# A change to a kernel

A Trainium2 kernel in raw Bass. Each change is traced through the code before it is run; then its result is given, and at the end why.

## The inputs

From the reference program:

~~~python
D_MODEL = 1024
BATCH = 1
SEQ = 256
DEPTH = 1
D_MIX = D_MODEL
HG_WIDTH = D_MIX // 2
HG_DK = 128
HG_DV = 128
HG_HEADS = HG_WIDTH // HG_DV
HG_CHUNK = 64
NSA_WIDTH = D_MIX - HG_WIDTH
NSA_DH = 64
NSA_HEADS = NSA_WIDTH // NSA_DH
NSA_KV_HEADS = 2
NSA_GROUP = NSA_HEADS // NSA_KV_HEADS
CMP_LEN = 32
CMP_STRIDE = 16
SLC_LEN = 64
SLC_TOPK = 16
WIN = 512
Q_BLOCK = 128
PLE_DIM = 256
PEER_HEADS = 8
PEER_NKEYS = 128
PEER_N = PEER_NKEYS * PEER_NKEYS
PEER_DKEY = 256
PEER_TOPK = 16
PEER_TOKEN_BLOCK = 128
EPS = 1e-6
KV_WIDTH = NSA_KV_HEADS * NSA_DH
SPLIT_SIZES = (HG_WIDTH, HG_WIDTH, HG_WIDTH, HG_WIDTH, NSA_WIDTH,
               KV_WIDTH, KV_WIDTH, KV_WIDTH, KV_WIDTH, KV_WIDTH, KV_WIDTH, 3 * NSA_HEADS)
SPLIT_POINTS = tuple(int(v) for v in np.cumsum(SPLIT_SIZES)[:-1])
D_IN = int(sum(SPLIT_SIZES))
DEPTH_2 = 2
SB_HEADS = 8
SB_HEAD_DIM = 64
SB_WIDTH = SB_HEADS * SB_HEAD_DIM
RET_HEADS = 4
RET_HEAD_DIM = 128
RET_WIDTH = RET_HEADS * RET_HEAD_DIM
def setup_inputs(seed=0):
    out = dict(first_inputs(seed))
    for name, value in second_inputs(seed + 1).items():
        if name != "x":
            out[name + "_2"] = value
    return out
def setup_inputs(seed=0):
    import zlib
    import numpy as np
    out = dict(_drawn_inputs(seed))
    spreads = {}
    factors = {'hg_lb_logits': 4.315,
     'hg_out_norm': 3.004,
     'nsa_q_norm': 2.741,
     'nsa_k_norm': 2.976,
     'ple_gate_norm': 8.0,
     'sb_q_gain_2': 8.0,
     'sb_k_gain_2': 8.0,
     'ret_out_gain_2': 7.243,
     'gla_b_alpha_2': 3.708,
     'gla_out_gain_2': 7.808,
     'ffn_norm_g_2': 3.412,
     'ffn_conv_b_2': 8.0}
    for name, (base, spread) in spreads.items():
        noise = np.random.default_rng([zlib.crc32(name.encode()), seed]).standard_normal(out[name].shape)
        drawn = base * np.exp(spread * noise) if base else spread * noise
        out[name] = __import__('jax').numpy.asarray(drawn.astype(out[name].dtype))
    for name, factor in factors.items():
        out[name] = (out[name] * factor).astype(out[name].dtype)
    return out
~~~

## The kernel

This version passes the check below. Parts that the changes do not touch are left out, as marked.

~~~python
from contextlib import ExitStack
import numpy as np
import concourse.bass as bass
from concourse import mybir
F32 = mybir.dt.float32
U32 = mybir.dt.uint32
F32R = mybir.dt.float32r
I32 = mybir.dt.int32
ALU = mybir.AluOpType
ACT = mybir.ActivationFunctionType
X = mybir.AxisListType.X
P = 128
T, D = 256, 1024
TT, KD = T // P, D // P
EPS = 1e-6
BIG = 1e30
CH = 64
NCH = T // CH
FIRST_STICKS, FIRST_STEP, STICK_EVERY = 16, 40, 17
HH, DK = 4, 128
HG_DV, GLA_DV = 128, 256
NH, NG, DH = 8, 2, 64
CMP_LEN, CMP_STRIDE = 32, 16
NCMP = (T - CMP_LEN) // CMP_STRIDE + 1
PH, NK, TOPK = 8, 128, 16
PAIRS = PH * TOPK
HPAIR = 2
UNITS = PH // HPAIR * TT
UROWS = HPAIR * TOPK
PAIR_UNITS = UNITS // TT
SK_ORDER = [0, 1, PAIR_UNITS, PAIR_UNITS + 1] + [c + PAIR_UNITS * tt for c in range(2, PAIR_UNITS) for tt in range(TT)]
GATHER_SLOTS = 8
VALUE_SLOTS = GATHER_SLOTS + 4
DIAGS = 8
EARLY_CASTS = {12: 0, 21: 1, 26: 2}
LATE_CAST = 2
EMBEDDING_TURN, EMBEDDING_AT = (1, 4), ((1, 14), (1, 18))
EMBEDDING_TURN_READ, EMBEDDING_READ = (1, 10), (1, 25)
GATE_STEPS = {2: (0, 0, 0), 5: (0, 0, 2), 8: (0, 0, 1), 11: (0, 1, 0), 14: (0, 1, 2), 17: (0, 1, 1),
# ... lines 40 to 48 stand in the diff
def rows_in_slot(u, b):
# ... lines 50 to 56 stand in the diff
FT = DFF // P
FCH = FT // 2
FHALF = 2048
FUNITS = 3 * FCH
HQ, HF, HI, HGT, NQ, NKC, NVC, NKS, NVS, NKW, NVW, NGATE, D_IN1 = (
    0, 512, 1024, 1536, 2048, 2560, 2688, 2816, 2944, 3072, 3200, 3328, 3352)
RING = 3
G_MIX, G_LB, FIRST_ROWS = 0, 8, 16
G_OUT1, G_PLE, G_MIX2, G_FFN2, G_OUT2, G_OUT3 = 16, 24, (32, 40), (48, 56), 64, 72
G_SBQ, G_SBK, G_NQ, G_KC, G_KS, G_KW, G_BAL, G_COLS = 80, 81, 82, 83, 84, 85, 86, 90
G_ROWS, G_ONE = G_COLS - FIRST_ROWS, G_OUT2
CW_ROWS = 4 * FT
C_COLS = {}
_at = 0
for _name, _n in (("ident", P), ("dist", TT * T), ("cbias", TT * NH * NCMP), ("cmask", TT * NCMP),
                  ("cos", TT * 64), ("sin", TT * 64), ("decay", HH * T), ("negstrict", P), ("negones", P),
                  ("sbmask", P), ("causal", CH), ("sel", NH * NCMP), ("blk", NH), ("iota", TOPK)):
    C_COLS[_name] = (_at, _at + _n)
    _at += _n
C_WIDTH = _at
SIDE = (0, 384)
SLOPES = [2.0 ** (-8.0 * (i + 1) / NH) for i in range(NH)]
def shape_constants():
    c = np.zeros((P, C_WIDTH), np.float32)
    def put(name, a):
        lo, hi = C_COLS[name]
        c[:a.shape[0], lo:hi] = a.reshape(a.shape[0], -1)
    p = np.arange(P)
    t = p[:, None] + P * np.arange(TT)[None, :]
    put("ident", np.eye(P))
    dist = (t[:, :, None] - np.arange(T)).astype(np.float64)
    put("dist", np.where(dist >= 0, dist, BIG))
    cend = np.arange(NCMP) * CMP_STRIDE + CMP_LEN - 1
    dc = (t[:, :, None] - cend).astype(np.float64)
    sl = np.asarray(SLOPES)[None, None, :, None]
    put("cbias", np.where(dc[:, :, None] >= 0, -sl * dc[:, :, None], -BIG * sl))
    put("cmask", (dc >= 0).astype(np.float32))
    inv = np.float32(10000.0) ** (-np.arange(64, dtype=np.float32) / np.float32(64))
    ang = (t[:, :, None].astype(np.float32) * inv).astype(np.float32)
    put("cos", np.cos(ang))
    put("sin", np.sin(ang))
    lg = np.log(1.0 - np.exp2(-5.0 - np.arange(HH)))
    d = np.arange(T)[None, :] - p[:, None]
    put("decay", np.where(d[:, None] >= 0, np.exp(lg[None, :, None] * np.maximum(d, 0)[:, None]), 0.0) * DK ** -0.5)
    put("negstrict", -(p[:, None] > p[None, :]).astype(np.float32))
    put("negones", -np.ones((P, P)))
    put("sbmask", (p[:, None] < p[None, :]).astype(np.float32))
    put("causal", ((p % CH)[:, None] <= np.arange(CH)[None, :]).astype(np.float32))
    hn = np.arange(NH * NCMP)
    put("sel", (np.arange(NCMP)[:, None] == (hn % NCMP)[None, :]).astype(np.float32))
    put("blk", ((hn // NCMP)[:, None] == np.arange(NH)[None, :]).astype(np.float32))
    put("iota", np.tile(np.arange(TOPK, dtype=np.float32), (P, 1)))
    return c
W_IN = (5, 6, 4, 0, 1, 2, 3)
def weight_chunks():
    out = [("w_in", c) for c in W_IN] + [("w_out", c) for c in range(2)]
    out += [("peer_wq", c) for c in range(4)] + [("ple_proj", 0)] + [("ple_gate_w", c) for c in range(2)]
    out += [("even_w_in", c) for c in range(7)] + [("even_w_out", c) for c in range(2)]
    out += [("up0", c) for c in range(FCH)] + [("down0", c) for c in range(FCH)]
    out += [("odd_w_in", c) for c in (6, 0, 1, 2, 3, 4, 5)] + [("odd_w_out", c) for c in range(2)]
    out += [("up1", c) for c in range(FCH)] + [("down1", c) for c in range(FCH)]
    return out
CHUNKS = weight_chunks()
CHUNK_AT = {}
for _i, (_n, _c) in enumerate(CHUNKS):
    CHUNK_AT.setdefault(_n, _i)
CONSTANTS_BEHIND = 5
BESIDE_RING = (CHUNK_AT["peer_wq"] + 2, CHUNK_AT["ple_proj"])
N_BESIDE = 4
def ring_plan():
    group, last, loads = [], [], []
    for i, (name, c) in enumerate(CHUNKS):
        if i in BESIDE_RING:
            group.append(None)
            continue
        second_half = name.startswith("down") and c % 2 == 1
        beside = second_half or i == CHUNK_AT["odd_w_in"]
        if not beside:
            last.append(i)
            loads.append(0)
# ... lines 137 to 139 left out
    return [(n % RING, side, sum(loads[n % RING:n + 1:RING]), last[n - RING] + 1 if n >= RING else 0) if entry else None
# ... lines 141 to 156 left out
PLAN = bank_plan()
# ... lines 158 to 174 left out
MIX_UNITS, MIX_HOME = split_plan()
# ... lines 176 to 178 left out
def scalar_casts(j):
    return sum(j_ not in VECTOR_CASTS for j_ in range(j + 1))
# ... lines 181 to 190 left out
TILE_BANK = {("out1", 0): 2, ("peer", 0): 2, ("out1", 1): 0, ("peer", 1): 2, ("ple", 0): 4, ("ple", 1): 4}
# ... lines 192 to 200 left out
def two_blocks(nc, a, consts, out):
    with ExitStack() as ctx:
# ... lines 203 to 218 left out
        with ExitStack() as outside_ffn:
            mixed, proj, arena, k2tok, state, wX = (outside_ffn.enter_context(nc.sbuf_tensor(*t, F32)) for t in (
# ... lines 221 to 260 left out
        routes = sb("routes", [P, UNITS * UROWS], U32)
        dots = sb("dots", [P, UNITS * UROWS])
        gatew = sb("gatew", [P, UNITS * UROWS])
# ... lines 264 to 289 left out
        v_slots = [mixed[:, 0, :], mixed[:, 1, :], reset[:], aTm[:].rearrange("p a n -> p (a n)"),
                   proj[:, 0:1024], wX[:, 2048:3072], wX[:, 3072:4096], proj[:, 1024:2048]]
        v_slots += [ring[:, RING_PLACE[CHUNK_AT["peer_wq"] + 3][0], 1024 * j:1024 * j + 1024] for j in range(VALUE_SLOTS - GATHER_SLOTS)]
# ... lines 293 to 304 left out
        root_diag, root_row = dots, gatew
# ... lines 306 to 342 left out
        u_landed = [sem(f"u_landed{i}") for i in range(GATHER_SLOTS)]
        v_landed = [sem(f"v_landed{i}") for i in range(VALUE_SLOTS)]
        u_used, v_pe_used, v_dve_used, diag_ready, token_ready = map(sem, (
            "u_used", "v_pe_used", "v_dve_used", "diag_ready", "token_ready"))
# ... lines 347 to 364 left out
        def value_landed(u, b):
            return v_landed[value_slot(u, b)], 16 * (len(rows_in_slot(u, b)) + 1)
# ... lines 367 to 376 left out
        rows_on_vector = psf[:, 512 * TILE_BANK["ple", 1]:512 * TILE_BANK["ple", 1] + D]
# ... lines 378 to 422 left out
        def mix_free(j):
            i, half = MIX_UNITS[j]
            if half == 0 and MIX_HOME[j][0] != "key":
                return mix_done, sum(1 for i_, half_ in MIX_UNITS[:j + 1] if half_ == 0 and MIX_HOME[MIX_AT[i_, 0]][0] != "key")
# ... lines 427 to 439 left out
        def unit_free(j):
            before, k = unit_weights(j - 2)[0], (j - 2) % FUNITS
            if k < 2 * FCH and k % 2 == 0:
                return unit_done, (j - 2) // FUNITS * FCH + k // 2 + 1
            return chunk_done, before + 1
# ... lines 445 to 453 left out
        def _(sp):
            for tt in range(TT):
                sp.dma_start(h[:, tt, :], a["x"][0, tt * P:(tt + 1) * P, :]).then_inc(x_in[tt], 16)
            for i, (name, c) in enumerate(CHUNKS):
# ... lines 458 to 474 left out
                if i == CHUNK_AT["even_w_in"]:
                    sp.wait_ge(v_pe_used, pe_rows_before(UNITS - 1, UROWS) - 1)
                    sp.wait_ge(v_dve_used, vec_rows_before(UNITS - 1, LAST_IN_RING + 1))
# ... lines 478 to 494 left out
        def _(pe):
# ... lines 496 to 585 left out
            def split_unit(i, half, steps, last_step, tiles=None):
# ... lines 587 to 592 left out
                for tile in tiles:
                    for step in steps:
# ... lines 595 to 599 left out
                        for k in range(lo.shape[1]):
                            ends = last_step and step == steps[-1]
                            if features:
# ... lines 603 to 605 left out
                                last = mm(o, w[:, k, tile * P:tile * P + m], x_[:, k, :], start=(step == k == 0), stop=(ends and k == KD - 1))
                            else:
# ... lines 608 to 610 left out
                                last = mm(o, x_[:, k_, tile * P:(tile + 1) * P], row_of(w, k), start=(step == k_ == 0),
                                          stop=(ends and k_ == KD - 1), skip_group_check=True)
# ... lines 613 to 944 left out
            def key_scores(u, n_read):
                place_, c, tt = SK_ORDER.index(u), u % PAIR_UNITS, u // PAIR_UNITS
# ... lines 947 to 969 left out
            key_scores(PAIR_UNITS, 3)
            tile_query(1, 1, 0)
            key_scores(PAIR_UNITS + 1, 4)
            for c, bank in ((2, 2), (3, 0)):
                both_queries(c, bank)
                for tt in range(TT):
                    key_scores(c + PAIR_UNITS * tt, c + 3)
# ... lines 977 to 991 left out
            pe.wait_ge(sk_read, UNITS)
            for u in range(UNITS):
                if u == PAIR_UNITS:
                    pe.wait_ge(u_used, PAIR_UNITS * UROWS)
                for b in range(UROWS):
# ... lines 997 to 1000 left out
                    if v_on_pe(u, b):
# ... lines 1002 to 1004 left out
                        for half_ in range(2):
                            last = mm(ps[:, 4 + 2 * (u // PAIR_UNITS) + half_, :], diags[n % DIAGS], v_slots[value_slot(u, b)][:, 512 * half_:512 * half_ + 512],
                                      start=(u % PAIR_UNITS == b == 0),
                                      stop=(u % PAIR_UNITS == PAIR_UNITS - 1 and pe_rows_before(u, b + 1) == pe_rows_before(u, UROWS)),
                                      skip_group_check=True)
                        last.then_inc(v_pe_used, 1)
                    if (u, b) == (UNITS - 2, 8):
                        for half_ in range(2):
                            expert_turn(0, half_)
                    if u == UNITS - 1 and b in GATE_STEPS:
                        c, half_, step = GATE_STEPS[b]
                        if half_ == step == 0:
                            if c:
                                pe.wait_ge(u_used, UNITS * UROWS)
# ... lines 1019 to 1284 left out
        def _(act):
# ... lines 1286 to 1344 left out
            def mix_cast(j, *first):
                i, home = MIX_UNITS[j][0], MIX_HOME[j]
                act.wait_ge(*loaded(i))
                before = [j_ for j_ in range(j) if MIX_HOME[j_] == home]
                if before:
                    act.wait_ge(*mix_free(before[-1]))
# ... lines 1351 to 1463 left out
            def token_copied(tt):
# ... lines 1465 to 1467 left out
                do(token_tile(tt), hn[:, tt, :], ACT.Copy).then_inc(token_ready, 1)
# ... lines 1469 to 1476 left out
            exps(4)
            first_sigmoid(1, 1, block(1)[:, 512:1024]).then_inc(sig_ready, 1)
            act.wait_ge(cl_forget, 1)
            do(block(3), block(1), ACT.Ln).then_inc(cl_log, 1)
            weights_copied(3)
            exps(5)
            decays(0)
            token_copy(2, 0, HI, 512)
            weights_copied(4)
            exps(6)
            last_decay(0)
            weights_copied(5)
            exps(7)
            token_copy(2, 1, HI, 512)
            weights_copied(6)
            keys_to_tokens(0, 0, 5)
            weights_copied(7)
            keys_to_tokens(0, 1, 5)
            for tt in range(TT):
                first_sigmoid(3, tt, tokens(HGT, 512, tt)).then_inc(sig_ready, 1)
                if tt == 0:
                    root("nsa_o0", NH)
                    root("hg0", HH)
            tile_turn("out1", 0, (1,))
            for i in range(NH, TT * NH):
                if i >= NH + 2:
                    weights_copied(i - 2)
                exps(i)
            do(std[0:1, ROOTS.index("peer0"), 31:32], ident[0:1, 0:1], ACT.Sqrt)
            weights_copied(TT * NH - 2)
            tile_square(0, 0)
            weights_copied(TT * NH - 1)
            tile_square(0, 1)
            root("peer0", 1)
            tile_turn("peer", 0, (1,))
            root("hg1", HH)
            root("nsa_o1", NH)
            query(0, ps[:, 2, :], slice(0, 1))
            scores_out(0)
            token_copied(0)
            tile_turn("out1", 1, (0, 1))
            tile_square(1, 0)
            tile_square(1, 1)
            root("peer1", 1)
            def logits_exp(u):
                part = slice(u * UROWS, (u + 1) * UROWS)
                act.wait_ge(idx_ready, u + 1)
                do(gatew[:, part], gatew[:, part], ACT.Exp).then_inc(best_exp, 1)
            def head_gelu(u, hd):
                part = slice(u * UROWS + hd * TOPK, u * UROWS + (hd + 1) * TOPK)
                act.wait_ge(u_used, part.stop)
                do(dots[:, part], dots[:, part], ACT.Gelu_apprx_tanh).then_inc(gelu_done, 1)
            logits_exp(0)
            query(1, ps[:, 0, :], slice(0, 1))
            scores_out(1)
            tile_turn("peer", 1, (0, 1))
            query(0, ps[:, 1, :], slice(1, 2))
            scores_out(PAIR_UNITS)
            query(1, ps[:, 0, :], slice(1, 2))
            scores_out(PAIR_UNITS + 1)
            for c, bank in ((2, 2), (3, 0)):
                query(c, psf[:, 512 * bank:512 * bank + 1024])
                for tt in range(TT):
                    scores_out(c + PAIR_UNITS * tt)
                head_gelu(0, c - 2)
            def embedding_copied():
                act.wait_ge(chunk_done, CHUNK_AT["ple_proj"] + 1)
                for side in (0, 1):
                    do(ple[:, side, :], pair(side), ACT.Copy).then_inc(pair_read[side], 1)
                token_copied(1)
            for u in range(UNITS):
                for b in range(UROWS):
                    if (u, b) == EMBEDDING_TURN_READ:
                        act.wait_ge(load_turned, 2)
                        do(pT.rearrange("p k t -> p (k t)"), ps[:, 0, :], ACT.Copy).then_inc(loadT_ready, 1)
                    if (u, b) == EMBEDDING_READ:
                        embedding_copied()
                    if u == UNITS - 2 and b in EARLY_CASTS:
                        mix_cast(MIX_AT[CHUNK_AT["ple_gate_w"], 0] + EARLY_CASTS[b], (idx_ready, UNITS))
                    if (u, b) == (UNITS - 1, LATE_CAST):
# ... lines 1557 to 1562 stand in the diff
                    if (u, b) == (UNITS - 2, 14):
                        expert_copy(0)
                    if u == UNITS - 1 and b == 24:
                        sqrt_table("ple")
                        expert_square(0)
                    if b == 8 and u + 1 < UNITS:
                        logits_exp(u + 1)
                    if b == 18 and u + 1 < UNITS:
                        head_gelu(u + 1, 0)
                    if v_on_pe(u, b):
                        n = pe_rows_before(u, b)
                        act.wait_ge(weights_ready, HPAIR * u + b // TOPK + 1)
                        if n >= DIAGS:
                            act.wait_ge(v_pe_used, n - DIAGS + 1)
                        do(diags[n % DIAGS], ident, ACT.Copy, scale=gatew[:, u * UROWS + b:u * UROWS + b + 1]).then_inc(diag_ready, 1)
            expert_copy(1)
            expert_square(1).then_inc(ss_ready, 1)
            root("ple", TT)
            do(std[0:1, ROOTS.index("ple"), 30:31], ident[0:1, 0:1], ACT.Sigmoid)
            i1 = CHUNK_AT["ple_gate_w"]
            even = MIX_AT[CHUNK_AT["even_w_in"], 0]
            act.wait_ge(rstd_ready, ROOTS.index("ple") + 1)
            act.wait_ge(gate_tile, 1)
            gate_sigmoid(0, 0).then_inc(ple_sig, 1)
            act.wait_ge(gate_tile, 2)
            gate_sigmoid(1, 0).then_inc(ple_sig, 1)
            mix_cast(even)
            def copy_scaled(i, col, kind, name):
                src, k = chunk(i), ROOTS.index(name)
                act.wait_ge(rstd_ready, k + 1)
                for tt in range(TT):
                    last = do(tokens(col, 512, tt), src[:, tt, :], kind, scale=rstd[:, k, tt:tt + 1])
                last.then_inc(pair_read[PLAN[i][0]], 1)
            for c in range(2):
                act.wait_ge(chunk_done, i1 + c + 1)
                gate_sigmoid(c, 1).then_inc(pair_read[PLAN[i1 + c][0]], 1)
                if c == 0:
                    mix_cast(even + 1)
                    half_turn("mix2a", 0)
                    half_squares("mix2a", 0)
            mix_cast(even + 2)
            mix_cast(even + 3)
            sqrt_table("mix2a")
            half_turn("mix2a", 1)
            half_squares("mix2a", 1)
            root("mix2a", TT)
            i1 = CHUNK_AT["even_w_in"]
            mix_cast(even + 4)
            mix_cast(even + 5)
            for c in range(3):
                copy_scaled(i1 + c, 512 * c, ACT.Copy, "mix2a")
                if c == 1:
                    for j in STICK_UNITS[0:2]:
                        mix_cast(j)
                    root("sbqk", 32)
                    for j in STICK_UNITS[2:4]:
                        mix_cast(j)
            for b, g in enumerate((G_SBQ, G_SBQ, G_SBK, G_SBK)):
                act.wait_ge(qk_turned, 4 + b + 1)
                do(block(b // 2)[:, 512 * (b % 2):512 * (b % 2) + 512], ps[:, 4 + b, :], ACT.Copy,
                   scale=gcol[:, g:g + 1]).then_inc(qk_read, 1)
            W = T + P
            free = 1 - PLAN[i1 + 6][0]
            outs = MIX_AT[CHUNK_AT["even_w_out"], 0]
            chain = 0
            for i in range(NH + 1):
                if i < NH:
                    e = block(4 + i % 2)[:, 0:W]
                    act.wait_ge(sb_z, i + 1)
                    if i >= 2:
                        act.wait_ge(sb_sp, i - 1)
                    do(e, ps[:, 4 + i % 2, 0:W], ACT.Abs).then_inc(act_chain, 1)
                    chain += 1
                    act.wait_ge(act_chain, chain)
                    do(e, e, ACT.Exp, scale=-1.0).then_inc(act_chain, 1)
                    chain += 1
                    act.wait_ge(act_chain, chain)
                    do(e, e, ACT.Ln, bias=1.0).then_inc(sb_l, 1)
                if i >= 1:
                    u = i - 1
# ... lines 1643 to 1753 left out
        def _(dve):
# ... lines 1755 to 1856 left out
            def mix_split(j):
# ... lines 1858 to 1860 left out
                if j in VECTOR_CASTS:
                    dve.wait_ge(*loaded(MIX_UNITS[j][0]))
                    before = [j_ for j_ in range(j) if MIX_HOME[j_] == MIX_HOME[j]]
                    dve.wait_ge(*(mix_free(before[-1]) if before else (qk_turned, 8)))
# ... lines 1865 to 2140 left out
            tile_mean(0)
            tile_norm(0)
            tile_turn("peer", 0)
            hg_mean(1)
            combine(1)
            hg_mixed(1)
            attention_mean(1)
            attention_norm(1)
            small = k2tok[:].rearrange("p t n -> p (t n)")
            top_v, top_i, top_f = (grid(small[:, 64 * j:64 * j + 64], 2 * HPAIR, TOPK) for j in range(3))
            best_v, best_i = (grid(small[:, 192 + UROWS * j:192 + UROWS * (j + 1)], HPAIR, TOPK) for j in range(2))
            place, pick = (small[:, 256 + 64 * j:320 + 64 * j] for j in range(2))
            halves = [small[:, 384 + UROWS * j:384 + UROWS * (j + 1)] for j in range(3)]
            st = state[:].rearrange("p c n -> p (c n)")
            cand, rest, onehot = st[:, 0:512], st[:, 512:1024], st[:, 1024:2048]
            def best16(src, left, vals, idx, n):
                for j in range(n):
                    ins = v.max(vals[:, j, 0:8], src[:, j, :])
                link(ins)
                for j in range(n):
                    v.max_index(idx[:, j, 0:8], vals[:, j, 0:8], src[:, j, :])
                    ins = v.match_replace(left[:, j, :], vals[:, j, 0:8], src[:, j, :], -3e38)
                link(ins)
                for j in range(n):
                    ins = v.max(vals[:, j, 8:16], left[:, j, :])
                link(ins)
                for j in range(n):
                    ins = v.max_index(idx[:, j, 8:16], vals[:, j, 8:16], left[:, j, :])
                link(ins)
            def best_keys(u, hd):
                dve.wait_ge(sk_read, SK_ORDER.index(u) + 1)
                two = slice(2 * hd, 2 * hd + 2)
                best16(grid(unit_scores(u), 2 * HPAIR, NK)[:, two], grid(rest, 2 * HPAIR, NK)[:, two], top_v[:, two], top_i.bitcast(U32)[:, two], 2)
                v.tensor_copy(top_f[:, two], top_i.bitcast(U32)[:, two])
                link(v.tensor_tensor(grid(grid(cand, HPAIR, TOPK * TOPK)[:, hd, :], TOPK, TOPK), over(top_v[:, 2 * hd, :], (P, TOPK, TOPK)),
                                     top_v[:, 2 * hd + 1, :].unsqueeze(1).broadcast_to((P, TOPK, TOPK)), ALU.add))
            def best_sums(hd):
                one = slice(hd, hd + 1)
                best16(grid(cand, HPAIR, TOPK * TOPK)[:, one], grid(rest, HPAIR, TOPK * TOPK)[:, one],
                       best_v[:, one], best_i.bitcast(U32)[:, one], 1)
            def places(u):
                bi = small[:, 192 + UROWS:192 + 2 * UROWS].bitcast(U32)
                v.tensor_scalar(halves[0].bitcast(U32), bi, 4, None, ALU.logical_shift_right)
                v.tensor_scalar(halves[1].bitcast(U32), bi, 15, None, ALU.bitwise_and)
                logits = grid(gatew[:, u * UROWS:(u + 1) * UROWS], HPAIR, TOPK)
                link(v.tensor_tensor(logits, best_v, best_v[:, :, 0:1].broadcast_to((P, HPAIR, TOPK)), ALU.subtract))
                place4 = place.rearrange("p (h c k) -> p h c k", h=HPAIR, c=2)
                for side in range(2):
                    ins = v.tensor_copy(place4[:, :, side, :], grid(halves[side].bitcast(U32), HPAIR, TOPK))
                link(ins)
                link(v.tensor_tensor(grid(onehot, 2 * UROWS, TOPK), cview("iota").unsqueeze(1).broadcast_to((P, 2 * UROWS, TOPK)),
                                     over(place, (P, 2 * UROWS, TOPK)), ALU.is_equal))
            def route(u):
                hot = onehot.rearrange("p (h k j) -> p h k j", h=2 * HPAIR, k=TOPK)
                link(v.tensor_tensor(hot, hot, top_f.unsqueeze(2).broadcast_to((P, 2 * HPAIR, TOPK, TOPK)), ALU.mult))
                link(v.tensor_reduce(pick, grid(onehot, 2 * UROWS, TOPK), X, ALU.add))
                pick4 = pick.rearrange("p (h c k) -> p h c k", h=HPAIR, c=2)
                link(v.scalar_tensor_tensor(grid(halves[2], HPAIR, TOPK), pick4[:, :, 0, :], float(NK), pick4[:, :, 1, :], ALU.mult, ALU.add))
                v.tensor_copy(routes[:, u * UROWS:(u + 1) * UROWS], halves[2]).then_inc(idx_ready, 1)
            def products(u, lo, n):
                for b in range(u * UROWS + lo, u * UROWS + lo + n):
                    row = arena[:, b % GATHER_SLOTS, :]
                    dve.wait_ge(u_landed[b % GATHER_SLOTS], 16 * (b // GATHER_SLOTS + 1))
                    v.scalar_tensor_tensor(row, row, 1.0, token_tile(u // PAIR_UNITS), ALU.mult, ALU.mult,
                                           accum_out=dots[:, b:b + 1]).then_inc(u_used, 1)
            def best_shares(u):
                w_ = gatew[:, u * UROWS:(u + 1) * UROWS]
                w3 = grid(w_, HPAIR, TOPK)
                total, share = (small[:, 480 + HPAIR * j:480 + HPAIR * (j + 1)] for j in range(2))
                dve.wait_ge(best_exp, u + 1)
                link(v.tensor_reduce(total, w3, X, ALU.add))
                link(v.reciprocal(share, total))
                link(v.tensor_tensor(w3, w3, over(share, (P, HPAIR, TOPK)), ALU.mult))
            def head_weights(u, hd):
                part = slice(u * UROWS + hd * TOPK, u * UROWS + (hd + 1) * TOPK)
                dve.wait_ge(gelu_done, HPAIR * u + hd + 1)
                v.tensor_tensor(gatew[:, part], gatew[:, part], dots[:, part], ALU.mult).then_inc(weights_ready, 1)
            def weighted_row(u, b):
                n = vec_rows_before(u, b)
                dve.wait_ge(*value_landed(u, b))
# ... lines 2221 to 2231 stand in the diff
                if vec_rows_before(u, UROWS):
                    dve.wait_ge(v_dve_used, vec_rows_before(u, UROWS))
                for at in (slice(0, D),) if tt == 0 else (slice(0, 512), slice(512, D)):
                    v.tensor_tensor(h[:, tt, at], h[:, tt, at], psf[:, 2048 + D * tt:][:, at], ALU.add).then_inc(h_ready, 1)
            def expert_copy(tt):
                dve.wait_ge(tile_turned, 2 * TILE_TURNS.index(("ple", tt)) + 1)
                for k in range(4):
                    ins = v.tensor_scalar(m_hi[:, k, tt * P:(tt + 1) * P], ps[:, TILE_BANK["ple", tt], k * P:(k + 1) * P],
                                          gcol[:, G_PLE + k:G_PLE + k + 1], None, ALU.mult)
                ins.then_inc(xT_low, 1)
            def expert_low(tt, half_):
                dve.wait_ge((xT_low, xT_high)[half_], TILE_TURNS.index(("ple", tt)) + 1)
                for k in range(4 * half_, 4 * half_ + 4):
                    at = slice(tt * P, (tt + 1) * P)
                    ins = v.scalar_tensor_tensor(m_lo[:, k, at], ps[:, TILE_BANK["ple", tt] + half_, k % 4 * P:(k % 4 + 1) * P],
                                                 gcol[:, G_PLE + k:G_PLE + k + 1], m_hi[:, k, at].bitcast(F32), ALU.mult, ALU.subtract)
                ins.then_inc(m_lo_ready, 1)
            def gated_tile(c, tt):
                g_ = proj[:, c * 1024 + 512 * tt:c * 1024 + 512 * tt + 512]
                at = slice(512 * c, 512 * c + 512)
                link(v.tensor_tensor(g_, g_, ple[:, tt, at], ALU.mult))
                return v.tensor_tensor(h[:, tt, at], h[:, tt, at], g_, ALU.add)
            def both_rows(u, lo, n):
                for b in range(lo, lo + n):
                    if u + 1 < UNITS:
                        products(u + 1, b, 1)
                    if not v_on_pe(u, b):
                        weighted_row(u, b)
            gate = MIX_AT[CHUNK_AT["ple_gate_w"], 0]
            for hd in range(HPAIR):
                best_keys(0, hd)
            for hd in range(HPAIR):
                best_sums(hd)
            places(0)
            route(0)
            tile_residual(1)
            tile_mean(1)
            dve.wait_ge(token_ready, 1)
            products(0, 0, 1)
            tile_norm(1)
            for hd in range(HPAIR):
                best_keys(1, hd)
            for hd in range(HPAIR):
                best_sums(hd)
            products(0, 1, 7)
            places(1)
            route(1)
            products(0, 8, 12)
            best_shares(0)
            products(0, 20, 12)
            head_weights(0, 0)
            for u in range(UNITS):
                more, after_ = u + 2 < UNITS, u + 1 < UNITS
                if u + 1 == PAIR_UNITS:
                    dve.wait_ge(token_ready, 2)
                if more:
                    best_keys(u + 2, 0)
                both_rows(u, 0, 3)
                if u:
                    head_weights(u, 1)
                both_rows(u, 3, 3)
                if u == PAIR_UNITS:
                    expert_sum(0)
                if more:
                    best_keys(u + 2, 1)
                both_rows(u, 6, 6)
                if u == 0:
                    head_weights(0, 1)
                if u == UNITS - 2:
                    expert_copy(0)
                if not after_:
                    mix_split(gate + 3)
                if more:
                    best_sums(0)
                if after_:
                    best_shares(u + 1)
                both_rows(u, 12, 5)
                if more:
                    best_sums(1)
                if u == UNITS - 2:
# ... lines 2312 to 2319 left out
                if u == UNITS - 2:
                    mix_split(gate + 1)
                both_rows(u, 22, 5)
                if u == UNITS - 2:
# ... lines 2324 to 2452 left out
            def conv_ffn(layer):
# ... lines 2454 to 2459 left out
                for c in range(FCH):
                    dve.wait_ge(unit_done, layer * FCH + c + 1)
                    u_, v_ = (grid(pair(PLAN[i1 + c][0])[:, 512 * m:512 * m + 512], 2, T) for m in range(2))
# ... lines 2463 to 2466 left out
                    link(v.tensor_tensor(us, u_, root_over(2), ALU.mult))
# ... lines 2468 to 2568 left out
        def _(pool):
# ... lines 2570 to 2607 left out
            def route_of(u, b):
                return bass.IndirectOffsetOnAxis(ap=routes[:, u * UROWS + b:u * UROWS + b + 1], axis=0)
            def gather_u(u, b):
                n = u * UROWS + b
                if n >= GATHER_SLOTS:
                    pool.wait_ge(u_used, n - GATHER_SLOTS + 1)
                pool.indirect_dma_start(arena[:, b % GATHER_SLOTS, :], None, a["peer_u"][0], route_of(u, b))\
                    .then_inc(u_landed[b % GATHER_SLOTS], 16)
            def gather_v(u, b):
                held = rows_in_slot(u, b)
                if held:
                    if v_on_pe(*held[-1]):
                        pool.wait_ge(v_pe_used, pe_rows_before(*held[-1]) + 1)
                    else:
                        pool.wait_ge(v_dve_used, vec_rows_before(*held[-1]) + 1)
                pool.indirect_dma_start(v_slots[value_slot(u, b)], None, a["peer_v"][0], route_of(u, b))\
                    .then_inc(v_landed[value_slot(u, b)], 16)
            pool.wait_ge(idx_ready, 1)
            for b in range(UROWS):
                gather_u(0, b)
            pool.wait_ge(chunk_done, CHUNK_AT["peer_wq"] + 3)
            for u in range(UNITS):
                if u + 1 < UNITS:
                    pool.wait_ge(idx_ready, u + 2)
                for b in range(UROWS):
                    if u + 1 < UNITS:
                        gather_u(u + 1, b)
                    if (u, b) == (0, len(query_rows)):
                        pool.wait_ge(sk_done, UNITS - TT)
                    if (u, b) == (0, len(query_rows) + 1):
                        pool.wait_ge(sk_done, UNITS)
# ... lines 2639 to 2659 left out
~~~

## The check

Each version is built for the chip and then run in the instruction-level simulator with its race detector on. The run must end, and the outputs must be finite and agree with the reference within bounds. A version can fail by a data race, a semaphore race, a deadlock, NaN or inf, wrong values, a read of memory that it has not written, or a refusal by the build. The simulator fills memory that was never written with NaN and refuses most reads of bytes that still belong to an earlier tile.

## Change 1, to the kernel above

~~~diff
--- before.py
+++ after.py
@@ -40,9 +40,10 @@
               20: (1, 0, 0), 23: (1, 0, 2), 26: (1, 0, 1)}
 SCORE_BANKS = 2
 LAST_ON_PE = (0, 3, 6)
+VECTOR_EVERY = 4
 TOKEN_BANK = (6, 2)
 def v_on_pe(u, b):
-    return u < UNITS - 1 or b % GATHER_SLOTS in LAST_ON_PE
+    return b % VECTOR_EVERY != VECTOR_EVERY - 1 if u < UNITS - 1 else b % GATHER_SLOTS in LAST_ON_PE
 def value_slot(u, b):
     return (u * UROWS + b) % VALUE_SLOTS
 LAST_IN_RING = max(b for b in range(UROWS) if value_slot(UNITS - 1, b) >= GATHER_SLOTS)
@@ -50,7 +51,7 @@
     rows_ = [(u_, b_) for u_ in range(u + 1) for b_ in range(UROWS if u_ < u else b)]
     return [row for row in rows_ if value_slot(*row) == value_slot(u, b)]
 def pe_rows_before(u, b):
-    return u * UROWS + sum(v_on_pe(u, b_) for b_ in range(b))
+    return sum(v_on_pe(u_, b_) for u_ in range(u) for b_ in range(UROWS)) + sum(v_on_pe(u, b_) for b_ in range(b))
 def vec_rows_before(u, b):
     return u * UROWS + b - pe_rows_before(u, b)
 DFF = 2816
@@ -1557,6 +1558,7 @@
                         mix_cast(MIX_AT[CHUNK_AT["ple_gate_w"], 0] + 3, (u_used, UNITS * UROWS))
                     if (u, b) == (UNITS - 1, 0):
                         act.wait_ge(m_lo_ready, 2)
+                        act.wait_ge(v_dve_used, vec_rows_before(UNITS - 1, 0))
                         do(rows_on_vector, h[:, 1, :], ACT.Copy).then_inc(token_ready, 1)
                     if u and b == 4:
                         head_gelu(u, 1)
@@ -2221,11 +2223,15 @@
                 dve.wait_ge(weights_ready, HPAIR * u + b // TOPK + 1)
                 if n:
                     dve.wait_ge(v_dve_used, n)
-                else:
-                    dve.wait_ge(token_ready, TT + 1)
-                ends = n + 1 == vec_rows_before(u, UROWS)
-                v.scalar_tensor_tensor(h[:, 1, :] if ends else rows_on_vector, v_slots[value_slot(u, b)], gatew[:, u * UROWS + b:u * UROWS + b + 1],
-                                       rows_on_vector, ALU.mult, ALU.add).then_inc(v_dve_used, 1)
+                before = after = h[:, u // PAIR_UNITS, :]
+                if u == UNITS - 1:
+                    before = rows_on_vector
+                    if n == vec_rows_before(u, 0):
+                        dve.wait_ge(token_ready, TT + 1)
+                    if n + 1 < vec_rows_before(u, UROWS):
+                        after = rows_on_vector
+                v.scalar_tensor_tensor(after, v_slots[value_slot(u, b)], gatew[:, u * UROWS + b:u * UROWS + b + 1],
+                                       before, ALU.mult, ALU.add).then_inc(v_dve_used, 1)
             def expert_sum(tt):
                 u = PAIR_UNITS * (tt + 1) - 1
                 dve.wait_ge(v_pe_used, pe_rows_before(u, UROWS))
~~~

### Trace

1. The hunks, in order.
   - `VECTOR_EVERY = 4` and `v_on_pe`: in units 0 to 6, rows with b%4 == 3 leave TensorE for VectorE. Unit 7 keeps its rule.
   - `pe_rows_before` becomes a true sum. It feeds every target of `v_pe_used`, `v_dve_used` and `diag_ready`, and the `diags` index.
   - ACT at (7,0) gains a wait on `v_dve_used` before copying `h[:, 1, :]` to `rows_on_vector` (banks 4, 5).
   - `weighted_row` gets new operands: `h[:, u // PAIR_UNITS, :]` in place for units 0 to 6; unit 7 goes through PSUM as before.

2. Counts. UNITS = 8, UROWS = 32, PAIR_UNITS = 4. Units 0 to 6 hold 24 PE and 8 vector rows each; unit 7 holds 12 (residues 0, 3, 6) and 20. Hence `pe_rows_before(3,32)` = 96, `pe_rows_before(7,32)` = 180, `vec_rows_before(3,32)` = 32, `vec_rows_before(7,0)` = 56 and `vec_rows_before(7,32)` = 76. PE and vector counts sum to 256.

3. PE accumulation. Is a start or stop lost? `start=(u % PAIR_UNITS == b == 0)` needs b = 0 on PE: 0%4 is not 3, so (0,0) and (4,0) both start their groups. The stop needs `pe_rows_before(u, b + 1) == pe_rows_before(u, UROWS)`: in unit 3, b = 30 gives 96 = 96, and b = 31 is a vector row. In unit 7 it is b = 30 again. Each group has one start and one stop.

4. Diagonals. ACT uses n = `pe_rows_before(u, b)` and waits `v_pe_used, n - DIAGS + 1`. At (0,8), n = 6, so no wait. At (0,10), n = 8 waits for 1, the row that used diagonal 0. At (7,0), n = 168 waits for 161. PE's own definition of n is in left-out lines; unit 7 already made PE rows non-contiguous in the passing code.

5. Value slots. Could a gather overwrite a row still being read? The slot is (32u+b)%12, so the previous holder is 12 rows earlier. 12 and 32 are multiples of 4, so vector rows in units 0 to 6 occupy only slots 3, 7 and 11. For (0,15), slot 3, held[-1] is (0,3): `v_on_pe` is false and Pool waits `v_dve_used, vec_rows_before(0,3) + 1` = 1. For (1,3), row 35, the holder is row 23 = (0,23), whose vector count is 5, so the wait is 6. For (7,3), slot 11, the holder is (6,23): wait 54. The reader waits `value_landed`, (len+1)*16 on that slot's own semaphore, and only one gather per slot is in flight. The Trainium skill's DMA page says the full increment of 16 means all data landed, and each slot has its own semaphore, as that page asks.

6. The ring wait of SP: `pe_rows_before(UNITS - 1, UROWS) - 1` = 179. The only PE row excluded is (7,30), slot (224+30)%12 = 2, outside the ring. LAST_IN_RING is 27 (slot 11), and its PE row is the 179th. The vector target, `vec_rows_before(7, 28)`, covers rows 25 and 26. This closes.

7. Vector rows into `h`. Who wrote `h[:, 0, :]` before row (0,3), which has n = 0 and so no `v_dve_used` wait? `tile_residual`, `tile_mean` and `tile_norm` for tile 0 precede it, and its products wait `token_ready` 1, posted after ACT copies `hn[:, 0, :]`, the normalised product. That chain means the norm has read `h[:, 0, :]` and finished. The residual body itself is left out. Later rows wait `v_dve_used, n`, which closes the same-engine read-after-write that the VectorE page warns the DRAIN does not cover.
   Tile 1 starts at (4,3) with n = 32, far after `tile_residual(1)` and `tile_norm(1)`. ACT's `tile_square(1, ...)` feeds `root("peer1", 1)`, needed by that norm, so those reads are over.

8. `expert_sum(0)` runs in unit 4 after rows 3 to 5. It waits `v_pe_used` 96 and `v_dve_used` 32: the last `h[:, 0, :]` row is n = 31, (3,31), so it is covered. The row (4,3), n = 32, touches `h[:, 1, :]` only. Readers of tile 0 afterwards go by `h_ready`, whose increments are unchanged.

9. Unit 7 hand-off. ACT waits `v_dve_used` 56, that is, through (6,31), then copies `h[:, 1, :]`, which holds the 24 vector rows of units 4 to 6. Row (7,1), n = 56, waits `token_ready` 3 since `n == vec_rows_before(u, 0)`. Rows 56 to 74 write `rows_on_vector`; n = 75 gives n+1 = 76, not below 76, so `after` stays `h[:, 1, :]`. Its write follows ACT's read through token_ready. `expert_sum(1)` waits 76. Banks 4, 5 versus PE's 6, 7: no bank is shared there.

10. Does a cycle form? ACT at (7,0) needs DVE to finish unit 6. DVE in unit 6 needs from ACT `head_gelu(6, 1)` at (6,4), `logits_exp(7)` at (6,8), `expert_copy(0)` at (6,14), `head_gelu(7, 0)` at (6,18) and the casts at (6,12), (6,21), (6,26); all precede (7,0) in ACT's queue.
    DVE at (u,15) needs gather_v(u,15), which needs DVE's (u,3), and gather_u(u+1,15), which needs product (u+1,7). Both are earlier. ACT at b = 18 waits for products of (u+1) through 15, reached at DVE's (u,15). When DVE stands before (6,22) for a cast at (6,21), ACT's diagonal wait reaches back only to about PE row (6,10), whose gather is 12 rows behind on its slot.

11. Unit 0 start. Row (0,7) makes DVE wait for Pool, which may stop at `sk_done` at the `len(query_rows)` rows. Does key scoring need DVE past (0,7)? The printed ACT lines before its loop need `u_used` of unit 0 only (`head_gelu(0, c - 2)`), complete before DVE's loop. Whether `scores_out` waits on a later `best_keys` is in left-out lines, so this stays a residual risk.

12. Weights. Row (u,3) waits weights_ready 2u+1. For u = 0 `head_weights(0, 0)` precedes the loop; for b = 19 the second head is weighted before both_rows(u, 12, 5). In unit 7, row 1 already required the first head by the end of unit 6. No printed row asks for its own later increment.

13. Operands. `scalar_tensor_tensor` takes two SBUF [128, 1024] fp32 tensors at partition 0 and a [128, 1] SBUF scalar, in place on in1. The start quadrants agree, so the two-input hang condition on the VectorE page is not met. Slots 3, 7 and 11 already served vector rows in unit 7 (b = 7, 23, 15).

14. Weighing: the riskiest new access is ACT's read of `h[:, 1, :]` after in-place vector accumulation, closed by `act.wait_ge(v_dve_used, vec_rows_before(UNITS - 1, 0))`. Counts, slots and flags agree, and the sums merely split between PSUM and `h`. The remaining doubt is unit 0's start-up dependence. The forecast is a pass.

Verdict before the run: it passes the check (chance of passing: 83 in 100).

### Result

The version passed the check. It also gave the right result on a Trainium2 chip.

## Why change 1 passed

A near version deadlocked:

~~~text
DeadlockException: Deadlock detected!
simulate(): machine quiescent with 8 timeline(s) still parked — deadlock:
  Core 0: ACT waits for PE, PE waits for ACT.
  Core 0: ACT is stuck at I-6776 (Activation, kernel.py:1579): v_pe_used (Sem215) is 24 and must be >= 25. PE I-1325 (Matmult, kernel.py:1007) would add 1, but comes 2 instructions after I-1323, where PE is stuck; 155 more instructions would add to it.
  Core 0: PE is stuck at I-1323 (EventSemaphore, just before kernel.py:1007): diag_ready (Sem217) is 24 and must be >= 33. ACT I-6776 (Activation, kernel.py:1579) would add 1, but ACT is stuck at it; 155 more instructions would add to it.
[cut]
~~~

From that version to this one:

~~~diff
--- before.py
+++ after.py
@@ -52,5 +52,5 @@
     return [row for row in rows_ if value_slot(*row) == value_slot(u, b)]
 def pe_rows_before(u, b):
-    return u * UROWS + sum(v_on_pe(u, b_) for b_ in range(b))
+    return sum(v_on_pe(u_, b_) for u_ in range(u) for b_ in range(UROWS)) + sum(v_on_pe(u, b_) for b_ in range(b))
 def vec_rows_before(u, b):
     return u * UROWS + b - pe_rows_before(u, b)
~~~

The easiest place to break is the running row count. `v_on_pe` now sends `b % VECTOR_EVERY == VECTOR_EVERY - 1` rows of units 0 to 6 to VectorE, so each such unit gives PE 24 rows, not 32. The old prefix `u * UROWS` was true only while every unit before the last ran wholly on PE.

The line `return sum(v_on_pe(u_, b_) for u_ in range(u) for b_ in range(UROWS)) + ...` keeps it right: row (1,0) gets n = 24, so ACT waits for `v_pe_used` 17, already reachable.

The near version differs in that line alone. There row (1,0) gets n = 32, and ACT's `act.wait_ge(v_pe_used, n - DIAGS + 1)` asks for 25, while unit 0 supplies 24: I-6776 parks. PE stands at I-1323 wanting `diag_ready` 33, which is n + 1, with 24 delivered. Each needs the other's next increment. The message's remaining 155, with the 24 done and the one pending, make 180, the true total of PE rows.

The rule comes from the code: the target of a semaphore raised by 1 must be at least the number of increments issued up to and including the event it waits for, and no more than can be issued while the waiter is parked. In this version `vec_rows_before`, a difference from the same count, stays true as well.

The trace in hindsight. The forecast was right. Step 2 decided it, with 24 PE rows per early unit and totals 180 and 76; step 4 applied it to the diagonals, and steps 5 and 6 to the value slots and the ring. Step 4 (PE's definition of n), step 7 (bodies of `tile_residual`, `tile_norm` and `tile_square`), step 11 and part of step 12 (`head_weights` of later units) rested on left-out lines. The pass settles step 11's doubt about a start-up cycle through `sk_done` in the simulator, and the chip run gave the right result. The trace did not work out what the old prefix would do at (1,0): 25 asked, 24 available.

To carry over. When a change moves some loop items to another engine, recompute every cumulative count that assumed whole units per engine, and compare the first semaphore target after the unit boundary with the increments really issued.
